# A change to a kernel

A Trainium2 kernel in raw Bass. Each change is traced through the code before it is run; then its result is given, and at the end why.

## The inputs

From the reference program:

~~~python
D_MODEL = 1024
BATCH = 1
SEQ = 512
DEPTH = 1
DEC_BATCH = 8
DEC_SEQ = 4
PAST_LEN = 2048
PAGE_SIZE = 128
SSD_HEADS = 8
SSD_HEAD_DIM = 64
SSD_INNER = SSD_HEADS * SSD_HEAD_DIM
SSD_GROUPS = 2
SSD_STATE = 128
SSD_CONV = 4
SSD_CHUNK = 128
CONV_DIM = SSD_INNER + 2 * SSD_GROUPS * SSD_STATE
ATT_HEADS = 8
ATT_HEAD_DIM = 64
ATT_INNER = ATT_HEADS * ATT_HEAD_DIM
IDX_HEADS = 8
IDX_DIM = 64
TOPK_MAX = 256
Q_BLOCK = 128
N_BUCKETS = 32
MAX_DISTANCE = 128
MEM_TOKENS = 256
MEM_HEADS = 4
MEM_HEAD_DIM = 128
MEM_INNER = MEM_HEADS * MEM_HEAD_DIM
PEER_HEADS = 8
PEER_KEYS = 128
PEER_EXPERTS = PEER_KEYS * PEER_KEYS
PEER_HALF = 128
PEER_QDIM = 2 * PEER_HALF
PEER_TOPK = 16
PEER_BLOCK = 128
MIX_WIDTH = SSD_INNER + ATT_INNER
IN_SPLITS = (SSD_INNER, CONV_DIM, SSD_HEADS, ATT_INNER, ATT_INNER, ATT_INNER, IDX_HEADS * IDX_DIM, IDX_DIM, IDX_HEADS)
IN_COLS = sum(IN_SPLITS)
ALPHA = (2.0 * DEPTH) ** 0.25
BETA = (8.0 * DEPTH) ** -0.25
LN_EPS = 1e-5
~~~

The reference program's inputs, by name, type and shape:

~~~text
x_prompt: float32 [1, 512, 1024]
mem_prompt: float32 [1, 256, 1024]
x_sample: float32 [8, 4, 1024]
cache_k: float32 [161, 128, 8, 64]
cache_v: float32 [161, 128, 8, 64]
cache_kidx: float32 [161, 128, 64]
cache_mem_k: float32 [8, 256, 4, 128]
cache_mem_v: float32 [8, 256, 4, 128]
state_ssm: float32 [8, 8, 64, 128]
state_conv: float32 [8, 3, 1024]
page_table: int32 [8, 16]
w_in: float32 [1024, 3664]
conv_w: float32 [4, 1024]
conv_b: float32 [1024]
dt_bias: float32 [8]
a_log: float32 [8]
d_skip: float32 [8]
ssd_norm_w: float32 [512]
rel_bias: float32 [32, 8]
w_out: float32 [1024, 1024]
ln1_g: float32 [1024]
ln1_b: float32 [1024]
w_cq: float32 [1024, 512]
w_ck: float32 [1024, 512]
w_cv: float32 [1024, 512]
w_co: float32 [512, 1024]
ln2_g: float32 [1024]
ln2_b: float32 [1024]
peer_wq: float32 [1024, 2048]
peer_subkeys: float32 [8, 2, 128, 128]
peer_u: float32 [16384, 1024]
peer_v: float32 [16384, 1024]
ln3_g: float32 [1024]
ln3_b: float32 [1024]
~~~

## The kernel

This version passes the check below. Parts that the changes do not touch are left out, as marked.

~~~python
import itertools
from contextlib import ExitStack
import numpy as np
import concourse.bass as bass
from concourse import mybir
F32 = mybir.dt.float32
F32R = mybir.dt.float32r
I32 = mybir.dt.int32
U32 = mybir.dt.uint32
ALU = mybir.AluOpType
ACT = mybir.ActivationFunctionType
AX_X = mybir.AxisListType.X
P = 128
D = 1024
KD = D // P
SEQ, NB, TS = 512, 8, 4
NS = NB * TS
NT = SEQ + NS
HALF = NT // 2
NTILE = SEQ // P + 1
STILE = NTILE - 1
# ... lines 22 to 28 left out
MH, MD, MEM = 4, 128, 256
PH, NKEYS, TOPK = 8, 128, 16
# ... lines 31 to 54 left out
def cols(t):
    return slice(t * P, t * P + rows(t))
class Link:
    def __init__(self, eng, own):
        self.eng, self.own, self.count = eng, own, {}
    def count_up(self, ins, sem):
        self.count[id(sem)] = self.count.get(id(sem), 0) + 1
        ins.then_inc(sem, 1)
    def __call__(self, ins, sem=None):
        sem = self.own if sem is None else sem
        self.count_up(ins, sem)
        self.eng.wait_ge(sem, self.count[id(sem)])
class Ctx:
    def __init__(self, nc, A):
        self.nc, self.A = nc, A
        self.stack, self.sems = ExitStack(), []
        self.psum = self.stack.enter_context(nc.psum_tensor("psum", [P, 8, 512], F32))
        self.bank = [self.psum[:, i] for i in range(8)]
    def pair(self, i):
        return self.psum[:, 2 * i:2 * i + 2, 0:HALF]
    def keep(self, stack, name, shape, side="left"):
        return stack.enter_context(self.nc.sbuf_tensor(name, shape, F32, side=side))
    def sem(self, name, software_dma=False):
        s = self.nc.alloc_semaphore(name)
        if not software_dma:
            self.sems.append(s)
        return s
# ... lines 82 to 161 left out
    dst, near = logit_bank(c, i), q - (NST - 2)
# ... lines 163 to 176 left out
        dst = c.bank[(2 if i < STEPS_IN_FRONT else 5) + m % 2]
# ... lines 178 to 184 left out
def key_logits(c, i):
# ... lines 186 to 189 left out
    dst, src = c.LS[:, g, q * KV_STEP:(q + 1) * KV_STEP], logit_bank(c, i)
    if q < NST - 2:
        nc.scalar.activation(dst, src[:, 0:KV_STEP], ACT.Identity, bias=c.farb[:, 0:1]).then_inc(z["logit"], 1)
    else:
        nc.scalar.activation(dst, src[:, 0:KV_STEP], ACT.Copy).then_inc(z["logit"], 1)
    if q == NST - 1:
# ... lines 196 to 198 left out
        nc.scalar.activation(c.LS[:, g, PAST:NKEY], src[:, 0:NS], ACT.Copy).then_inc(z["logit"], 1)
def stage_front(c):
    nc, A, bank = c.nc, c.A, c.bank
    RING = 3
    NROWS = (NB + 1) * (TS + 3)
    with ExitStack() as es:
        def sb(name, shape, dt=F32):
            return es.enter_context(nc.sbuf_tensor(name, shape, dt))
# ... lines 207 to 235 left out
        hT = c.key_room[:, 512:1024]
# ... lines 237 to 248 left out
        NKC, HB, HT = PAST // 512, NB // 2, H * TS
# ... lines 250 to 264 left out
        blk_in = [c.sem(f"wblk_in{i}") for i in range(RING)]
# ... lines 266 to 269 left out
        d_own, a_own = c.sem("ssd_dve"), c.sem("ssd_act")
# ... lines 271 to 293 left out
        def slot(name):
# ... lines 295 to 297 left out
        with nc.Block() as block:
            @block.sync
            def _(sp):
                def weights(i):
                    kind, j = blocks[i]
                    if i >= RING:
                        sp.wait_ge(f["filled"], last_of[blocks[i - RING]] + 1)
# ... lines 305 to 308 left out
                    sp.dma_start(wblk[:, i % RING], src).then_inc(blk_in[i % RING], 16)
# ... lines 310 to 375 left out
            def _(pe):
# ... lines 377 to 380 left out
                def project(kind, j):
                    i = blocks.index((kind, j))
                    pe.wait_ge(blk_in[i % RING], 16 * (i // RING + 1))
# ... lines 384 to 435 left out
                def memory(j):
                    i = blocks.index(("mem", j))
                    pe.wait_ge(blk_in[i % RING], 16 * (i // RING + 1))
# ... lines 439 to 517 left out
                def new_states():
# ... lines 519 to 522 left out
                    pe.wait_ge(s["xdd_ready"], NTILE)
# ... lines 524 to 543 left out
                def sample_index():
# ... lines 545 to 548 left out
                    for g in range(2):
                        for q in range(NKC + 1):
# ... lines 551 to 553 left out
                            for i in range(2):
                                pair = 2 * g + i
# ... lines 556 to 562 left out
                    pe.wait_ge(s["ynT_ev"], NTILE)
# ... lines 564 to 664 left out
            def _(act):
# ... lines 666 to 685 left out
                def gate(t):
# ... lines 687 to 691 left out
                    nc.scalar.activation(z[0:n, t], slot(name)[0:n], ACT.Silu).then_inc(f["emptied"], 1)
# ... lines 693 to 727 left out
                def turn_back(t):
                    n = rows(t)
                    act.wait_ge(s["ynT_mm"], t + 1)
                    nc.scalar.activation(c.mixedT[:, 0:4, cols(t)],
                                         bank[4][:, 0:4 * n].rearrange("p (k n) -> p k n", k=4),
                                         ACT.Copy).then_inc(s["ynT_ev"], 1)
# ... lines 734 to 751 left out
                def sample_past():
                    act.wait_ge(f["bias_st"], 16)
                    act.wait_ge(ix["sel_mm"], 1)
                    nc.scalar.activation(c.scores[:, 0:512], bank[4][:], ACT.Copy).then_inc(ix["past"], 1)
# ... lines 756 to 800 left out
                nc.scalar.activation(ssmo[:], bank[3][:].rearrange("p (k n) -> p k n", k=4),
                                     ACT.Copy).then_inc(s["ho_ev"], 1)
# ... lines 803 to 811 left out
                act.wait_ge(s["yn_ready"], NTILE)
# ... lines 813 to 1049 left out
            def _(pool):
# ... lines 1051 to 1077 left out
                for lo in (0, HD):
                    pool.dma_start(c.swapped[lo:lo + HD], c.qiT[HD - lo:P - lo, :, SEQ:NT]).then_inc(c.swap_in, 16)
# ... lines 1080 to 1099 left out
def stage_attention(c):
    nc, A, bank = c.nc, c.A, c.bank
# ... lines 1102 to 1104 left out
    NKC = PAST // 512
# ... lines 1106 to 1108 left out
    with ExitStack() as es:
        def sb(name, shape, dt=F32):
            return es.enter_context(nc.sbuf_tensor(name, shape, dt))
# ... lines 1112 to 1117 left out
        LS = c.LS
# ... lines 1119 to 1141 left out
        d_own = c.sem("att_dve")
        def slot(n):
            return kv_slot(c, n)
        NU = 4 * NST * HB
        with nc.Block() as block:
            @block.sync
            def _(sp):
# ... lines 1149 to 1151 left out
                for k in range(KD):
                    slot_user = max(n for n in range(NU) if n % KV_RING == k + 4)
                    sp.wait_ge(c.v_used, slot_user // HB - 2 * NST + 1)
                    sp.dma_start(c.G[:, k * D:(k + 1) * D], A["w_out"][:, k]).then_inc(c.w_in[k], 16)
# ... lines 1156 to 1161 left out
            def _(pe):
# ... lines 1163 to 1213 left out
                def sample_masks(g):
# ... lines 1215 to 1220 left out
                    for q in range(NKC + 1):
                        n, part = g * (NKC + 1) + q, min(q, NKC - 1)
# ... lines 1223 to 1287 left out
            def _(act):
                def attend(t, between={}):
# ... lines 1290 to 1298 left out
                    def spread(h):
# ... lines 1300 to 1303 left out
                        nc.scalar.activation(PT[:, h % 2, 0:t + 1], bank[2 + h % 2][:, 0:nk].rearrange(
                            "p (k q) -> p k q", q=P), ACT.Copy).then_inc(s["pt"], 1)
# ... lines 1306 to 1317 left out
                def turn_out(t):
                    act.wait_ge(s["attT_mm"], t + 1)
                    nc.scalar.activation(c.mixedT[:, 4:8, cols(t)], bank[2][:].rearrange("p (k q) -> p k q", k=4),
                                         ACT.Copy).then_inc(s["attT"], 1)
# ... lines 1322 to 1327 left out
                def sample_turn(g):
                    if g:
                        act.wait_ge(z["pv_mm"], g)
                    for q in range(5):
                        n = 5 * g + q
                        act.wait_ge(z["tr_mm"], n + 1)
                        if q < 4:
                            nc.scalar.activation(PTS[:, 4 * q:4 * q + 4],
                                                 bank[5 + n % 2][:].rearrange("p (k r) -> p k r", k=4),
                                                 ACT.Copy).then_inc(z["pt"], 1)
                        else:
                            nc.scalar.activation(PTS[0:NS, NPAGE], bank[5 + n % 2][0:NS, 0:P],
                                                 ACT.Copy).then_inc(z["pt"], 1)
                def sample_out(g):
                    act.wait_ge(z["ot_mm"], g + 1)
                    at = SEQ + HB * TS * g
                    nc.scalar.activation(c.mixedT[:, 4:8, at:at + HB * TS],
                                         bank[5 + 2 * g][:, 0:4 * HB * TS]
                                         .rearrange("p (k r) -> p k r", k=4), ACT.Copy).then_inc(z["ot"], 1)
# ... lines 1347 to 1362 left out
            def _(dve):
# ... lines 1364 to 1426 left out
                def mask_logits(g):
                    for q in range(NKC + 1):
# ... lines 1429 to 1431 left out
                        part = LS[:, g, q * 512:q * 512 + w]
# ... lines 1433 to 1460 left out
def layer_norm(c, link, r, mv, n, gb, out, pre, sqrt_done, count, done):
# ... lines 1462 to 1465 left out
    link(V.tensor_scalar(mv[0:n, 14:15], mv[0:n, 13:14], EPS, None, ALU.add), pre)
    link.eng.wait_ge(sqrt_done, count)
    link(V.reciprocal(mv[0:n, 15:16], mv[0:n, 14:15]))
# ... lines 1469 to 1475 stand in the diff
    last = NTILE - 1
    with ExitStack() as es:
        def sb(name, shape, dt=F32):
            return es.enter_context(nc.sbuf_tensor(name, shape, dt))
        w = c.G[:].rearrange("p (k n) -> p k n", k=KD)
# ... lines 1481 to 1504 left out
        d_own = c.sem("mm_dve")
# ... lines 1506 to 1508 left out
        with nc.Block() as block:
            @block.sync
            def _(sp):
# ... lines 1512 to 1521 left out
                for i in range(2, NTILE):
                    sp.wait_ge(s["res1"], i - 1)
                    rows_in(i)
                sp.wait_ge(s["mix"], NTILE)
# ... lines 1526 to 1529 left out
                sp.wait_ge(s["q_mm"], NTILE)
                for b in range(4, NB):
                    sp.dma_start(mvS[b], A["cmv"][b].rearrange("(k p) n -> p k n", p=P)).then_inc(s["mv_rest"], 16)
# ... lines 1533 to 1538 stand in the diff
                def mix(i):
                    if i == 1:
                        pe.wait_ge(s["res1"], 1)
                    if i >= 2:
                        pe.wait_ge(s["q_ev"], i - 1)
                    if i >= 3:
                        pe.wait_ge(s["oT"], i - 2)
                    for half in range(2):
                        for k in range(KD):
                            if i == 0 and half == 0:
                                pe.wait_ge(w_in[k], 16)
                            if i < last:
                                dst, first, end = bank[half], k == 0, k == KD - 1
                            else:
                                dst, first, end = bank[half][k % 4 * NS:(k % 4 + 1) * NS], k < 4, k >= 4
                            ins = nc.tensor.matmul(dst, c.mixedT[:, k, cols(i)], w[:, k, half * 512:(half + 1) * 512],
# ... lines 1555 to 1571 left out
                def queries(i, transposed):
# ... lines 1573 to 1576 left out
                    if i:
                        pe.wait_ge(s["q_ev"], i)
                    pe.wait_ge(s["res1"], min(i + 2, NTILE))
# ... lines 1580 to 1583 left out
                    ins.then_inc(s["q_mm"], 1)
                def queries_sample(transposed):
                    pe.wait_ge(s["tr"], transposed)
                    pe.wait_ge(s["q_ev"], last)
                    for k in range(KD):
                        ins = nc.tensor.matmul(bank[1][k % 4 * NS:(k % 4 + 1) * NS, :], c.hT[:, k, SEQ:NT], wcq[:, k],
                                               start=k < 4, stop=k >= 4)
                    ins.then_inc(s["q_mm"], 1)
# ... lines 1592 to 1596 left out
                def early_scores(j):
                    pe.wait_ge(c.wq_in[j], 16)
                    if j == 0:
                        pe.wait_ge(s["oS"], 1)
# ... lines 1601 to 1607 stand in the diff
                        pe.wait_ge(s["q_ev"], i + 1)
                    if i:
                        pe.wait_ge(s["pt"], i)
# ... lines 1611 to 1632 left out
                def transpose_sample():
                    pe.wait_ge(s["exp"], NTILE)
# ... lines 1635 to 1638 left out
                def outs_sample():
                    pe.wait_ge(s["pt"], NTILE)
# ... lines 1641 to 1657 left out
                def outs(i):
                    n = rows(i)
                    pe.wait_ge(s["pt"], i + 1)
                    pe.wait_ge(s["res1"], min(i + 3, NTILE))
# ... lines 1662 to 1668 left out
                def back(i):
# ... lines 1670 to 1675 left out
                    for half in range(2):
                        for h in range(MH):
                            dst, first, end = (bank[2 + half], h == 0, h == MH - 1) if i < last else (
# ... lines 1679 to 1713 left out
                back(last - 1)
                transpose_sample()
                outs_sample()
# ... lines 1717 to 1724 stand in the diff
                used = itertools.count(1)
                def sqrt(st, i, pre, done):
                    act.wait_ge(pre, i + 1)
# ... lines 1728 to 1732 left out
                def store_hT(i):
                    n = rows(i)
                    act.wait_ge(s["tr_mm"], next(used))
                    for half in range(2):
                        ins = nc.scalar.activation(c.hT[:, 4 * half:4 * half + 4, cols(i)],
                                                   bank[4 + half][:, 0:4 * n].rearrange("p (k n) -> p k n", k=4), ACT.Copy)
                    ins.then_inc(s["tr"], 1)
                def queries(i):
                    n = rows(i)
                    act.wait_ge(s["q_mm"], i + 1)
                    if i >= 2:
                        act.wait_ge(s["log_mm"], i - 1)
                    nc.scalar.activation(q[:, i % 2, :, 0:n], bank[1][:, 0:MH * n].rearrange("p (h n) -> p h n", h=MH),
                                         ACT.Copy).then_inc(s["q_ev"], 1)
                def exps(i):
# ... lines 1748 to 1755 left out
                    for h in range(MH):
                        if (i, h) == (last - 1, MH // 2):
                            act.wait_ge(s["q_mm"], NTILE)
                            nc.scalar.activation(qparts, bank[1][:], ACT.Copy).then_inc(s["qrow"], 1)
# ... lines 1760 to 1772 left out
                def outs(i):
# ... lines 1774 to 1777 left out
                    nc.scalar.activation(oT[:, :, 0:n], bank[0][:, 0:MH * n].rearrange("p (h n) -> p h n", h=MH),
                                         ACT.Copy).then_inc(s["oT"], 1)
# ... lines 1780 to 1784 left out
                def weights_sample():
                    act.wait_ge(s["zero"], 1)
                    act.wait_ge(s["trp_mm"], NTILE)
# ... lines 1788 to 1792 left out
                def outs_sample():
                    act.wait_ge(s["rden"], 1)
                    act.wait_ge(s["o_mm"], NTILE)
                    nc.scalar.activation(oS[:], bank[0][:], ACT.Copy, scale=rdenS[:, 0:1]).then_inc(s["oS"], 1)
                    act.wait_ge(s["fold_mm"], 1)
                    act.wait_ge(s["co_mm"], last)
                    nc.scalar.activation(oT[:, :, 0:NS], bank[1][:, 0:MH * NS].rearrange("p (h n) -> p h n", h=MH),
                                         ACT.Copy).then_inc(s["oT"], 1)
# ... lines 1801 to 1839 left out
            def _(dve):
# ... lines 1841 to 1890 left out
                rows_of = qm[:].rearrange("p b h n -> p (b h n)").rearrange("p (g x) -> p g x", g=4)
# ... lines 1892 to 1896 left out
                dve.wait_ge(s["log_mm"], NTILE)
                link(V.reduce_max(mx[:, last % 2, 0:1], bank[6][:, 0:MEM], AX_X))
                link(V.tensor_scalar(mx[:, last % 2, 0:1], mx[:, last % 2, 0:1], -SCALE, None, ALU.mult), s["max"])
                dve.wait_ge(s["exp"], NTILE)
# ... lines 1901 to 1904 left out
class Router:
# ... lines 1906 to 1914 left out
    def part(self, x, found, head, res, part):
        V, link, b = self.V, self.link, self.c.route
        i16, gi = found
        i = head % BATCH
        if part == 0:
            self.top16(b.v16[:, 0], i16[:, i, 0], x[:, 0:NKEYS])
        elif part == 1:
            self.top16(b.v16[:, 1], i16[:, i, 1], x[:, NKEYS:2 * NKEYS])
            link(V.tensor_scalar(b.cand[:, 0:TOPK], b.v16[:, 1], b.v16[:, 0, 0:1], None, ALU.add))
            link(V.tensor_tensor(b.cand[:, TOPK:NCAND].rearrange("p (a b) -> p a b", a=TOPK - 1),
                                 b.v16[:, 0, 1:TOPK].unsqueeze(2).to_broadcast([P, TOPK - 1, 8]),
                                 b.v16[:, 1, 0:8].unsqueeze(1).to_broadcast([P, TOPK - 1, 8]), ALU.add))
        else:
            self.top16(res[:, 2, head * TOPK:(head + 1) * TOPK], gi[:, i], b.cand[:])
    def head(self, x, found, head, res):
        for part in range(3):
            self.part(x, found, head, res, part)
    def convert(self, found, n):
        V, link, b = self.V, self.link, self.c.route
        i16, gi = found
        row, col, start = b.abf[:, 0:n, 0], b.abf[:, 0:n, 1], b.eq[:, 0, 0:n]
        link(V.tensor_scalar(b.ab[:, 0:n, 0], gi[:, 0:n], 3, None, ALU.logical_shift_right))
        link(V.tensor_copy(b.ab[:, 0:n, 1], gi[:, 0:n]))
        link(V.tensor_copy(b.abf[:, 0:n], b.ab[:, 0:n]))
        link(V.scalar_tensor_tensor(start, row, 2.0, row, ALU.is_ge, ALU.mult))
        link(V.scalar_tensor_tensor(col, start, -8.0, col, ALU.mult, ALU.add))
        link(V.tensor_scalar(row, row, 1.0, -1.0, ALU.max, ALU.add))
        link(V.tensor_copy(b.i16f[:, 0:n], i16[:, 0:n]))
    def pick(self, head, res):
        V, link, b, i = self.V, self.link, self.c.route, head % BATCH
        link(V.tensor_tensor(b.eq[:].rearrange("p q s n -> p (q s) n"),
                             b.abf[:, i].rearrange("p q s -> p (q s)").unsqueeze(2).to_broadcast([P, 2 * TOPK, TOPK]),
                             self.c.iota[:, 0:TOPK].unsqueeze(1).to_broadcast([P, 2 * TOPK, TOPK]), ALU.is_equal))
        link(V.tensor_tensor(b.eq[:], b.eq[:], b.i16f[:, i].unsqueeze(2).to_broadcast([P, 2, TOPK, TOPK]), ALU.mult))
        link(V.reduce_sum(res[:, 0:2, head * TOPK:(head + 1) * TOPK], b.eq[:], AX_X))
    def rows_of(self, res, first, n, out):
        V, link, b, s = self.V, self.link, self.c.route, slice(first, first + n)
        link(V.scalar_tensor_tensor(b.idf[:, 0:n], res[:, 1, s], float(NKEYS), res[:, 0, s], ALU.mult, ALU.add))
        src = b.idf[:, 0:n]
        link(V.tensor_copy(out, src.rearrange("p (g s) -> p g s", s=GS) if n == 64 else src), self.c.ids_ready)
class RouteBuffers:
    def __init__(self, c, stack):
        def sb(name, shape, dt=F32):
            return stack.enter_context(c.nc.sbuf_tensor(name, shape, dt))
        self.v16, self.cand = sb("v16", [P, 2, TOPK]), sb("cand", [P, NCAND])
        self.first, self.second, self.sample = ((sb("i16_" + n, [P, k, 2, TOPK], U32), sb("gi_" + n, [P, k, TOPK], U32))
                                                for n, k in (("first", BATCH), ("second", BATCH), ("sample", 2)))
        self.ab, self.abf = sb("ab", [P, BATCH, 2, TOPK], U32), sb("abf", [P, BATCH, 2, TOPK])
        self.i16f, self.eq = sb("i16f", [P, BATCH, 2, TOPK]), sb("eq", [P, 2, TOPK, TOPK])
        self.res = c.vecs[:, 0:3 * PH * TOPK].rearrange("p (q n) -> p q n", q=3)
        self.idf = c.vecs[:, 3 * PH * TOPK:3 * PH * TOPK + 64]
        self.SS = sb("S_sample", [P, 2, 2 * NKEYS])
BATCH = 4
ROUTED = 7
GS = 4
NG = NKEYS // GS
GR = GS + 1
def score_programs(c, room):
    nc, A, bank = c.nc, c.A, c.bank
# ... lines 1974 to 1988 stand in the diff
    h_split, d_own = c.sem("h_split"), c.sem("score_dve")
    c.h_split = h_split
    u, uH, uL = c.u, c.uH, c.uL
    def pool_scores(pool):
# ... lines 1993 to 2074 stand in the diff
            for i in range(3):
                router.part(S[:, 0, keys], b.second, h, b.res, i)
# ... lines 2077 to 2091 stand in the diff
ND = SEQ - P
GCOL = GS * ND
UNIT = 4
U_STEP = 4
# ... lines 2096 to 2103 stand in the diff
RH = 4
RB = 3
RG = 5
# ... lines 2107 to 2110 left out
STORES = 4
ACTS_BEHIND = 5
GATES_BEHIND = 7
NDOT = NG * GR
def at(r, step, base):
    return base if r is None else r * step + base
def dot_at(k):
    return (k // GS, k % GS) if k < NG * GS else (k - NG * GS, GS)
# ... lines 2119 to 2126 left out
def low_u(c, dve, n):
    dve.wait_ge(c.u_hi, n + 1)
    if n >= RU:
        dve.wait_ge(c.u_mm, n - RU + 1)
    c.nc.vector.tensor_tensor(c.uL[:, n % RU], c.u[:, n % RAW], c.uH[:, n % RU].bitcast(F32),
                              ALU.subtract).then_inc(c.u_split, 1)
def stage_activate(c):
    nc, A, bank = c.nc, c.A, c.bank
    S, hH, hL = c.S, c.hH, c.hL
    with ExitStack() as es:
        def sb(name, shape, dt=F32):
            return es.enter_context(nc.sbuf_tensor(name, shape, dt))
# ... lines 2139 to 2143 left out
        b = c.route
        gsum = sb("gsum", [P, PH])
        hot = c.hT[:].rearrange("p k n -> p (k n)")[:, 0:RH * 2 * UNIT * P].rearrange("p (r t n) -> p r t n", r=RH, n=P)
        G = c.G[:].rearrange("p (a j t) -> p a j t", a=2, t=TB)
# ... lines 2148 to 2150 left out
        d_own, hot_ready, gated, distance = c.sem("act_dve"), c.sem("hot_ready"), c.sem("hot_gated"), c.sem("hot_distance")
# ... lines 2152 to 2155 left out
        pool_scores, sp_scores, pe_scores, act_scores, dve_scores = score_programs(
            c, c.G[:])
        column = [bank[i] for i in (0, 1, 6, 7)]
# ... lines 2159 to 2165 stand in the diff
            for p in range(STILE):
                for st in range(TSTEP):
                    nc_, nd = STEP_COLS[p][st], STEP_DOTS[p][st]
                    routed, gates, first = st == (0 if p else 5), st == (0 if p else 7), st == 0 and p > 0
# ... lines 2170 to 2172 left out
                    for i in range(places):
# ... lines 2174 to 2176 left out
                        for _ in range(i * nd // places, (i + 1) * nd // places):
                            dot(k)
# ... lines 2179 to 2219 left out
        with nc.Block() as block:
            @block.sync
            def _(sp):
# ... lines 2223 to 2232 left out
                def store_gates(blk, i):
                    if i == 0:
                        sp.wait_ge(g_ev, (blk + 1) * BUNIT)
                    part = slice(i * (NG // STORES), (i + 1) * (NG // STORES))
# ... lines 2237 to 2266 left out
            def _(act):
                act_scores(act)
                def high_u(n):
# ... lines 2270 to 2272 left out
                    nc.scalar.activation(uH[:, n % RU], u[:, n % RAW], ACT.Copy).then_inc(u_hi, 1)
# ... lines 2274 to 2283 left out
                def slots_in(p):
# ... lines 2285 to 2287 left out
                    nc.scalar.activation(slot_ij.rearrange("p u q t -> p q u t"),
                                         bank[5][:, 0:2 * P].rearrange("p (q u t) -> p q u t", q=2, t=UNIT),
                                         ACT.Copy).then_inc(slots_ready, 1)
                def evict(n):
# ... lines 2292 to 2295 left out
                    nc.scalar.activation(G[:, blk % 2, :, j * UNIT:(j + 1) * UNIT],
                                         bank[2 + n % RB].rearrange("p (j t) -> p j t", t=UNIT),
                                         ACT.Copy).then_inc(g_ev, 1)
# ... lines 2299 to 2324 left out
                def flush(i):
                    if i == 0:
                        evict(NUNIT - 1)
# ... lines 2328 to 2334 stand in the diff
                def dot(k):
                    g, s = dot_at(k)
                    dve.wait_ge(c.ug_in[k % RG], 16 * (k // RG + 1))
                    if k == NG * GS:
                        dve.wait_ge(c.h_rep, 48)
                    if k:
                        dve.wait_ge(c.dot_done, k)
# ... lines 2342 to 2347 stand in the diff
                    link(V.reduce_max(gsum[:, 0:n], gm, AX_X))
                    link(V.tensor_tensor(gm, gm, gsum[:, 0:n].unsqueeze(2).to_broadcast([P, n, TOPK]),
                                         ALU.subtract), g_pre)
# ... lines 2351 to 2358 left out
                def late_picks(p, i):
                    if p > 1:
                        router.pick(BATCH + i, b.res)
                def hots(p, st, i):
# ... lines 2363 to 2367 left out
                        dve.wait_ge(g_mm, n - RH + 1)
                    made = UNIT + BY_DVE
                    V.tensor_tensor(hot[:, n % RH, 0:made], c.iota[:].unsqueeze(1).to_broadcast([P, made, P]),
# ... lines 2371 to 2386 stand in the diff
                    elif i == 3:
                        router.convert(b.second, BATCH)
                    else:
                        router.pick(i, b.res)
                def rest_of_sample(i):
                    if i < 3:
                        router.part(b.SS[:, 1], b.sample, 1, c.resS, i)
                    elif i == 3:
                        router.convert(b.sample, 2)
                    elif i < 6:
                        router.pick(i - 4, c.resS)
                    elif i == 6:
                        router.rows_of(c.resS, 0, 2 * TOPK, c.ids[:, :, GS])
# ... lines 2400 to 2407 stand in the diff
                        if st == 0 and i == 2:
                            dve.wait_ge(res_mm, p)
                        if i < 3:
                            router.part(scores_of(p + 1, st), b.first, st, b.res, i)
                        elif st % BATCH == BATCH - 1:
                            router.convert(b.first, BATCH)
                        elif st >= BATCH:
                            router.pick(st - BATCH, b.res)
                        if st == PH - 1 and i == 2:
                            router.pick(BATCH - 1, b.res)
                def columns(n):
                    if n >= AHEAD + 3:
                        low_u(c, dve, n)
                steps(columns, dot, tile_pre, nothing, late_picks, tile_gates, nothing, hots, nothing, route, nothing)
# ... lines 2422 to 2424 left out
            def _(pe):
                pe_scores(pe)
                def columns(n):
                    if n == 2:
                        pe.wait_ge(c.s_ev, 4 * PH)
                    pe.wait_ge(u_hi, n + 1)
                    if n == 0:
                        pe.wait_ge(c.h_split, 2 * KD)
# ... lines 2433 to 2458 left out
def stage_experts(c):
    nc, A, bank = c.nc, c.A, c.bank
    with ExitStack() as es:
        def sb(name, shape, dt=F32):
            return es.enter_context(nc.sbuf_tensor(name, shape, dt))
# ... lines 2464 to 2467 left out
        G, a = [c.G_group[0], G_rest[:]], [c.a_group[0], a_rest[:]]
# ... lines 2469 to 2479 left out
        d_own = c.sem("exp_dve")
# ... lines 2481 to 2495 left out
        with nc.Block() as block:
            @block.sync
            def _(sp):
                for j in range(2, GS):
                    sp.dma_start(v[j], A["v_rows"][j]).then_inc(v_in[j], 16)
                for i in range(RA):
                    sp.wait_ge(c.a_stored[i], 16 * len(range(i, NKEYS, RA)))
# ... lines 2503 to 2527 left out
                sp.wait_ge(fin["store"], 16 * NTILE)
            @block.gpsimd
            def _(pool):
                v_table = A["v_rows"].rearrange("j i d -> (j i) d")
                ids = c.ids[:].rearrange("p g s -> p (g s)")
# ... lines 2533 to 2535 left out
                nc.gpsimd.tensor_copy(idx[:, 0], ids[:, 0:GR]).then_inc(idx_now, 1)
# ... lines 2537 to 2565 left out
            def _(act):
                def body(r, b):
                    g = at(r, 2, b)
                    for j in range(GS):
# ... lines 2570 to 2572 left out
                        nc.scalar.activation(vH[:, j], v[j], ACT.Copy).then_inc(v_hi, 1)
                        if r is None and (b, j) == (0, 0):
                            nc.scalar.activation(gact[:], c.dot[:], ACT.Gelu_apprx_tanh).then_inc(gelu_done, 1)
                        act.wait_ge(w_full, n + 1)
                        nc.scalar.activation(wH[:, j], wf[:, j % 2], ACT.Copy).then_inc(w_hi, 1)
# ... lines 2578 to 2587 left out
            def _(dve):
# ... lines 2589 to 2609 left out
                def split(r, b, j):
                    n = at(r, 2, b) * GS + j
                    dve.wait_ge(v_hi, n + 1)
                    V.tensor_tensor(vL[:, j], v[j], vH[:, j].bitcast(F32), ALU.subtract).then_inc(v_split, 1)
                    dve.wait_ge(w_hi, n + 1)
                    V.tensor_tensor(wL[:, j], wf[:, j % 2], wH[:, j].bitcast(F32), ALU.subtract).then_inc(w_done, 1)
# ... lines 2616 to 2622 left out
                def body(r, b):
                    g, p = at(r, 2, b), b % 2
                    first = r is None and b == 0
# ... lines 2626 to 2654 left out
                for i, t in enumerate(FINAL):
# ... lines 2656 to 2658 left out
                    if t == 0:
                        dve.wait_ge(acc0, NG * GS + 1)
# ... lines 2661 to 2674 left out
            def _(pe):
# ... lines 2676 to 2683 left out
                def body(r, b):
                    g = at(r, 2, b)
                    if r is None and g == NG - 1:
                        for t in range(STILE - 1):
# ... lines 2688 to 2693 left out
                            if t == 0:
                                pe.wait_ge(accS, NG + 1)
# ... lines 2696 to 2709 left out
def build(nc, A, upto=99, dump=None):
    c = Ctx(nc, A)
    with c.stack, ExitStack() as right:
# ... lines 2713 to 2730 left out
        c.G = c.keep(right, "Gtile", [P, KD * D], "right")
        c.w_in = [c.sem(f"w_out_in{k}", True) for k in range(KD)]
        with ExitStack() as mid:
# ... lines 2734 to 2776 left out
            c.reset_semaphores()
            c.h = c.keep(right, "h", [P, NTILE, D], "right")
            hTs = right.enter_context(ExitStack())
# ... lines 2780 to 2785 stand in the diff
        c.ids, c.dot = c.stack.enter_context(nc.sbuf_tensor("gather_ids", [P, NG, GR], U32)), c.keep(c.stack, "dots", [P, NG, GR])
        c.ids_ready, c.dot_done, c.h_rep = c.sem("ids_ready"), c.sem("dot_done"), c.sem("h_rep")
        if dump and upto <= 6:
            return dump(c)
        c.S = c.keep(c.stack, "S", [P, STILE - 1, 2 * PH * NKEYS])
        c.acts = c.keep(c.stack, "acts", [P, RA, ND])
        c.G_group, c.a_group = [c.S[:, 0, 0:GCOL]], [c.S[:, 1, 0:GCOL].rearrange("p (j t) -> p j t", j=GS)]
        c.v_raw = [c.S[:, 2, j * D:(j + 1) * D] for j in range(2)]
        c.v_in, c.G_in = [c.sem(f"v_in{i}") for i in range(GS)], [c.sem(f"G_in{i}") for i in range(2)]
        c.u_in, c.a_stored = [c.sem(f"u_in{i}") for i in range(RAW)], [c.sem(f"a_stored{i}") for i in range(RA)]
        c.u_hi, c.u_split = c.sem("u_hi"), c.sem("u_split")
        with ExitStack() as routed:
# ... lines 2798 to 2804 stand in the diff
            c.uH, c.uL = (routed.enter_context(nc.sbuf_tensor(n, [P, RU, KD, P], F32R)) for n in ("uH", "uL"))
            stage_activate(c)
        hTs.close()
# ... lines 2808 to 2867 left out
    cut = lambda at, n: w_in[:, at:at + n]
# ... lines 2869 to 2918 left out
def kernel(**inputs):
# ... lines 2920 to 2922 left out
    arrays, A = {}, {}
    for name, a in layouts({k: np.asarray(v) for k, v in inputs.items()}).items():
        arrays[f"in_{name}"] = a
        A[name] = nc.dram_tensor(f"in_{name}", a.shape, mybir.dt.from_np(a.dtype), kind="ExternalInput").ap()
    for name, shape in OUTPUTS.items():
        A[name] = nc.dram_tensor(f"out_{name}", shape, F32, kind="ExternalOutput").ap()
    A["gates"] = nc.dram_tensor("gate_table", [NG, P, GCOL], F32, kind="Internal").ap()
# ... lines 2930 to 2933 left out
~~~

## The check

Each version is built for the chip and then run in the instruction-level simulator with its race detector on. The run must end, and the outputs must be finite and agree with the reference within bounds. A version can fail by a data race, a semaphore race, a deadlock, NaN or inf, wrong values, a read of memory that it has not written, or a refusal by the build. The simulator fills memory that was never written with NaN and refuses most reads of bytes that still belong to an earlier tile. The race detector takes semaphore waits and drains, with what follows from them, as order. Queue order serves between TensorE's matmuls and transposes, except in the row-tile case below; on another engine it does not order a compute instruction's write after an earlier compute instruction's read, whatever the distance. It also counts as data races, when nothing orders them, two engines on one PSUM bank and 32-partition quadrant, reads included; two matmuls from different row tiles of one tiling mode into one bank and quadrant; and two Pool instructions in which different Q7 cores both read or both write the same 16 partitions, the cores being counted from each operand's start partition. A wait on an engine's compute instruction covers its earlier compute instructions. Most reads of SBUF or PSUM bytes last written under another tensor's name are refused, padding included.

## Change 1, to the kernel above

~~~diff
--- before.py
+++ after.py
@@ -1469,7 +1469,9 @@
     link(V.scalar_tensor_tensor(r[0:n, :], r[0:n, :], mv[0:n, 12:13], gb[0:n, 0], ALU.subtract, ALU.mult))
     link(V.scalar_tensor_tensor(out[0:n, :], r[0:n, :], mv[0:n, 15:16], gb[0:n, 1], ALU.mult, ALU.add), done)
 WQ_RING = 3
-EARLY_Q = 2
+EARLY_Q = 3
+def q_bank(c, i):
+    return c.bank[(0, 2, 1, 3)[i % 4]]
 def stage_mix_memory(c):
     nc, A, bank = c.nc, c.A, c.bank
     mkT, mv_ = c.mkT, c.mv
@@ -1533,6 +1535,7 @@
                 sp.wait_ge(s["log_mm"], NTILE)
                 for j in range(WQ_RING):
                     sp.dma_start(c.wq[:, j], A["wq_blk"][j]).then_inc(c.wq_in[j], 16)
+                sp.dma_start(c.sk, A["subkeysT"]).then_inc(c.sk_in, 16)
             @block.tensor
             def _(pe):
                 used = itertools.count()
@@ -1601,7 +1604,7 @@
                     else:
                         pe.wait_ge(s["res2"], NTILE)
                     for k in range(KD):
-                        nc.tensor.matmul(c.pair(j)[:, 0], c.wq[:, j, k], c.hT[:, k, 0:HALF], start=k == 0,
+                        nc.tensor.matmul(q_bank(c, j)[:, 0:P], c.wq[:, j, k], c.hT[:, k, 0:P], start=k == 0,
                                          stop=k == KD - 1)
                 def logits(i):
                     if i < last:
@@ -1717,8 +1720,8 @@
                 fold_sample()
                 back(last)
                 transpose_h(last - 1, s["h2"])
-                early_scores(0)
-                early_scores(1)
+                for j in range(EARLY_Q):
+                    early_scores(j)
                 transpose_h(last, s["h2"])
             @block.scalar
             def _(act):
@@ -1974,15 +1977,16 @@
     NJ = 2 * PH
     RING = WQ_RING
     S, hH, hL = c.S, c.hH, c.hL
-    sizes = (RING * KD * P, NJ * NKEYS, 2 * NT, 2 * ROUTED * NKEYS)
+    REST = NT - P
+    sizes = (RING * KD * P, NJ * NKEYS, 2 * REST, 2 * PH * NKEYS)
     ends = list(itertools.accumulate(sizes))
     part = [room[:, end - n:end] for n, end in zip(sizes, ends)]
     wq = c.wq
-    sk = part[1].rearrange("p (j n) -> p j n", j=NJ)
+    sk, sk_in = c.sk, c.sk_in
     qp = part[2].rearrange("p (i n) -> p i n", i=2)
     S0 = part[3]
     SS = c.route.SS
-    sk_in, q_mm, q_ev = c.sem("sk_in"), c.sem("rq_mm"), c.sem("rq_ev")
+    q_mm, q_ev = c.sem("rq_mm"), c.sem("rq_ev")
     wq_in = c.wq_in
     s_mm, s_ev = c.sem("rs_mm"), c.sem("rs_ev")
     c.s_ev = s_ev
@@ -1993,82 +1997,101 @@
         for k in range(2):
             gather_u(c, pool, k)
     def sp_scores(sp):
-        for j in range(NJ):
-            if j >= RING:
-                sp.wait_ge(q_mm, j - RING + 1)
-                sp.dma_start(wq[:, j % RING], A["wq_blk"][j]).then_inc(wq_in[j % RING], 16)
-            if j == 1:
-                sp.dma_start(sk[:], A["subkeysT"]).then_inc(sk_in, 16)
-        for q in range(1, 4):
-            sp.dma_start(c.h[q * NS:(q + 1) * NS, STILE], c.h[0:NS, STILE]).then_inc(c.h_rep, 16)
+        for j in range(RING, 2 * NJ):
+            sp.wait_ge(q_mm, j - RING + 1)
+            sp.dma_start(wq[:, j % RING], A["wq_blk"][j % NJ]).then_inc(wq_in[j % RING], 16)
+            if j == NJ:
+                for q in range(1, 4):
+                    sp.dma_start(c.h[q * NS:(q + 1) * NS, STILE], c.h[0:NS, STILE]).then_inc(c.h_rep, 16)
         for n in range(RAW):
             sp.dma_start(u[:, n], A["uT"][n]).then_inc(c.u_in[n], 16)
+    def quarter_of(j):
+        return slice(j // 2 % 4 * NS, (j // 2 % 4 + 1) * NS)
     def pe_scores(pe):
-        def scores(j):
+        def first_scores(j):
             pe.wait_ge(q_ev, j + 1)
             if j == 0:
                 pe.wait_ge(sk_in, 16)
             if j >= 2:
-                pe.wait_ge(s_ev, 2 * (j - 1))
-            quarter = slice(j // 2 % 4 * NS, (j // 2 % 4 + 1) * NS)
-            for t in range(NTILE):
-                dst = bank[4 + j % 2][:, t * P:(t + 1) * P] if t < STILE else bank[6 + j % 2][quarter, 0:P]
-                ins = nc.tensor.matmul(dst, qp[:, j % 2, cols(t)], sk[:, j], start=True, stop=True)
+                pe.wait_ge(s_ev, j - 1)
+            nc.tensor.matmul(bank[4 + j % 2][:, 0:P], qp[:, j % 2, 0:P], sk[:, j],
+                             start=True, stop=True).then_inc(s_mm, 1)
+        def rest_scores(j):
+            pe.wait_ge(q_ev, NJ + j + 1)
+            pe.wait_ge(s_ev, NJ + j - 1)
+            for t in range(1, NTILE):
+                dst = bank[4 + j % 2][:, (t - 1) * P:t * P] if t < STILE else bank[6 + j % 2][quarter_of(j), 0:P]
+                ins = nc.tensor.matmul(dst, qp[:, j % 2, t * P - P:min(t * P, REST)], sk[:, j], start=True, stop=True)
             ins.then_inc(s_mm, 1)
-        for j in range(NJ):
-            pe.wait_ge(wq_in[j % RING], 16 * (j // RING + 1))
-            if j >= 2:
-                pe.wait_ge(q_ev, j - 1)
-            for q in range(1 if j < EARLY_Q else 0, 2):
+        for i in range(2 * NJ):
+            pe.wait_ge(wq_in[i % RING], 16 * (i // RING + 1))
+            if i >= 4:
+                pe.wait_ge(q_ev, i - 3)
+            tokens = slice(0, P) if i < NJ else slice(P, NT)
+            if i >= EARLY_Q:
                 for k in range(KD):
-                    ins = nc.tensor.matmul(c.pair(j % 2)[:, q], wq[:, j % RING, k],
-                                           c.hT[:, k, q * HALF:(q + 1) * HALF],
-                                           start=k == 0, stop=k == KD - 1)
-            ins.then_inc(q_mm, 1)
-            if j:
-                scores(j - 1)
-        scores(NJ - 1)
+                    ins = nc.tensor.matmul(q_bank(c, i)[:, 0:tokens.stop - tokens.start], wq[:, i % RING, k],
+                                           c.hT[:, k, tokens], start=k == 0, stop=k == KD - 1)
+                ins.then_inc(q_mm, EARLY_Q + 1 if i == EARLY_Q else 1)
+            if i > NJ:
+                rest_scores(i - NJ - 1)
+            elif i:
+                first_scores(i - 1)
+        rest_scores(NJ - 1)
     def act_scores(act):
-        def scores(j):
+        def first_scores(j):
             act.wait_ge(s_mm, j + 1)
-            if j == 2 * ROUTED:
-                act.wait_ge(h_split, 2 * KD)
-            quarter = slice(j // 2 % 4 * NS, (j // 2 % 4 + 1) * NS)
-            dst, i = (S0, j) if j < 2 * ROUTED else (c.S0_last, j - 2 * ROUTED)
-            nc.scalar.activation(dst[:, i * NKEYS:(i + 1) * NKEYS], bank[4 + j % 2][:, 0:P], ACT.Copy)
+            nc.scalar.activation(S0[:, j * NKEYS:(j + 1) * NKEYS], bank[4 + j % 2][:, 0:P], ACT.Copy).then_inc(s_ev, 1)
+        def rest_scores(j):
+            act.wait_ge(s_mm, NJ + j + 1)
+            quarter = quarter_of(j)
             nc.scalar.activation(SS[quarter, j // 8, (j % 2) * NKEYS:(j % 2 + 1) * NKEYS],
-                                 bank[6 + j % 2][quarter, 0:P], ACT.Copy).then_inc(s_ev, 1)
+                                 bank[6 + j % 2][quarter, 0:P], ACT.Copy)
             nc.scalar.activation(S[:, :, j * NKEYS:(j + 1) * NKEYS],
-                                 bank[4 + j % 2][:, P:STILE * P].rearrange("p (t n) -> p t n", t=STILE - 1),
+                                 bank[4 + j % 2][:, 0:(STILE - 1) * P].rearrange("p (t n) -> p t n", t=STILE - 1),
                                  ACT.Copy).then_inc(s_ev, 1)
-        for j in range(NJ):
-            act.wait_ge(q_mm, j + 1)
-            if j >= 2:
-                act.wait_ge(s_mm, j - 1)
-            nc.scalar.activation(qp[:, j % 2].rearrange("p (c t) -> p c t", c=2), c.pair(j % 2),
-                                 ACT.Copy).then_inc(q_ev, 1)
-            if j:
-                scores(j - 1)
-            for n in (0,) if j == NJ - 2 else range(1, AHEAD) if j == NJ - 1 else ():
+        for i in range(2 * NJ):
+            if i >= EARLY_Q:
+                act.wait_ge(q_mm, i + 1)
+            if i >= 2:
+                act.wait_ge(s_mm, i - 1)
+            n = P if i < NJ else REST
+            nc.scalar.activation(qp[:, i % 2, 0:n], q_bank(c, i)[:, 0:n], ACT.Copy).then_inc(q_ev, 1)
+            if i > NJ:
+                rest_scores(i - NJ - 1)
+            elif i:
+                first_scores(i - 1)
+            for n in (0,) if i == 2 * NJ - 2 else range(1, AHEAD) if i == 2 * NJ - 1 else ():
                 act.wait_ge(c.u_in[n], 16)
                 nc.scalar.activation(uH[:, n], u[:, n], ACT.Copy).then_inc(c.u_hi, 1)
-        scores(NJ - 1)
-    def dve_scores(dve):
+        rest_scores(NJ - 1)
+    def dve_scores(dve, dots):
         V = nc.vector
-        for k in range(KD):
+        b = c.route
+        router = Router(c, dve, Link(dve, d_own))
+        def split(k):
             V.tensor_copy(hH[:, k], c.hT[:, k, P:SEQ]).then_inc(h_split, 1)
             dve.wait_ge(h_split, 2 * k + 1)
             V.tensor_tensor(hL[:, k], c.hT[:, k, P:SEQ], hH[:, k].bitcast(F32), ALU.subtract).then_inc(h_split, 1)
+        for k in range(2):
+            split(k)
+        for h in range(PH):
+            dve.wait_ge(s_ev, 2 * (h + 1))
+            router.head(S0[:, h * 2 * NKEYS:(h + 1) * 2 * NKEYS], b.first, h, c.res0)
+            if h % BATCH == BATCH - 1:
+                router.convert(b.first, BATCH)
+                for i in range(h + 1 - BATCH, h + 1):
+                    router.pick(i, c.res0)
+                router.rows_of(c.res0, h // BATCH * 64, 64, c.ids[:, h // BATCH * NG // 2:(h // BATCH + 1) * NG // 2, 0:GS])
+        for k in range(2, KD):
+            split(k)
         dve.wait_ge(h_split, 2 * KD)
-        b = c.route
-        router = Router(c, dve, Link(dve, d_own))
         for h in range(ROUTED):
-            dve.wait_ge(s_ev, 4 * (h + 1))
+            dots(h)
+            dve.wait_ge(s_ev, NJ + 2 * (h + 1))
             keys = slice(h * 2 * NKEYS, (h + 1) * 2 * NKEYS)
-            for i in range(3):
-                router.part(S0[:, keys], b.first, h, c.res0, i)
-                if h == ROUTED - 1 and i == 1:
-                    low_u(c, dve, AHEAD)
+            if h == ROUTED - 1:
+                low_u(c, dve, AHEAD)
             if h == ROUTED - 2:
                 for n in range(AHEAD):
                     low_u(c, dve, n)
@@ -2077,15 +2100,11 @@
                 if h == ROUTED - 1 and i != 1:
                     low_u(c, dve, AHEAD + 1 + i // 2)
             if h == BATCH - 1:
-                router.convert(b.first, BATCH)
-                for i in range(BATCH):
-                    router.pick(i, c.res0)
-                router.rows_of(c.res0, 0, 64, c.ids[:, 0:NG // 2, 0:GS])
                 router.convert(b.second, BATCH)
                 for i in range(BATCH):
                     router.pick(i, b.res)
                 router.head(SS[:, 0], b.sample, 0, c.resS)
-        dve.wait_ge(s_ev, 4 * PH)
+        dve.wait_ge(s_ev, 2 * NJ)
     return pool_scores, sp_scores, pe_scores, act_scores, dve_scores
 TB = 32
 NTB = (SEQ - P) // TB
@@ -2096,8 +2115,9 @@
 TSTEP = P // (UNIT * U_STEP)
 LEAD = 4
 STEP_COLS = ((2,) * 7 + (1,), (9, 4, 4, 4, 4, 3, 4, 3), (9, 5, 4, 4, 5, 4, 4, 5), (9, 3, 3, 2, 3, 3, 2, 3))
-STEP_DOTS = ((0, 0, 1, 1, 1, 2, 2, 2), (13, 4, 3, 3, 3, 3, 4, 3), (8,) + (5,) * 7, (7, 6, 7, 8, 7, 7, 8, 8))
-TAIL_DOTS = (3, 3, 3, 2, 2, 1)
+SCORE_DOTS = (3, 3, 3, 4, 4, 4, 3)
+STEP_DOTS = ((3, 3, 3, 4, 4, 4, 4, 3), (10, 3, 2, 3, 2, 3, 2, 3), (7, 4, 3, 4, 3, 4, 3, 4), (6, 5, 5, 5, 5, 5, 5, 4))
+TAIL_DOTS = (3, 2, 1, 1, 1, 0)
 RAW = 4
 RU = 4
 AHEAD = 3
@@ -2159,7 +2179,7 @@
         def gates_of(p):
             return c.res0[:, 2] if p == 0 else b.res[:, 2] if p < STILE else c.resS[:, 2]
         def steps(columns, dot, tile_pre, gates_out, late_picks, tile_gates, slots_in, hots, unit, route, flush):
-            n = k = 0
+            n, k = 0, sum(SCORE_DOTS)
             for n in range(LEAD):
                 columns(n)
             n = LEAD
@@ -2328,7 +2348,6 @@
                 steps(columns, nothing, nothing, gates_out, nothing, nothing, slots_in, nothing, unit, nothing, flush)
             @block.vector
             def _(dve):
-                dve_scores(dve)
                 V = nc.vector
                 link = Link(dve, d_own)
                 router = Router(c, dve, link)
@@ -2342,6 +2361,10 @@
                     V.tensor_tensor_reduce(out=c.ug[:, k % RG], in0=c.ug[:, k % RG], in1=c.h[:, STILE if s == GS else 0],
                                            scale=1.0, scalar=0.0, op0=ALU.mult, op1=ALU.add,
                                            accum_out=c.dot[:, g, s:s + 1]).then_inc(c.dot_done, 1)
+                def dots_beside(h):
+                    for k in range(sum(SCORE_DOTS[:h]), sum(SCORE_DOTS[:h + 1])):
+                        dot(k)
+                dve_scores(dve, dots_beside)
                 def tile_pre(p):
                     gm = gates_of(p).rearrange("p (h s) -> p h s", s=TOPK)
                     n = gm.shape[1]
@@ -2371,16 +2394,7 @@
                                     slot_ij[:, j].rearrange("p q t -> p (q t)")[:, 0:made].unsqueeze(2)
                                     .to_broadcast([P, made, P]), ALU.is_equal).then_inc(hot_ready, 1)
                 def scores_of(t, h):
-                    return c.S0_last if t == 0 else S[:, t - 1, h * 2 * NKEYS:(h + 1) * 2 * NKEYS]
-                def rest_of_first(i):
-                    if i < 3:
-                        router.part(scores_of(0, ROUTED), b.first, ROUTED, c.res0, i)
-                    elif i == 3:
-                        router.convert(b.first, BATCH)
-                    elif i < 8:
-                        router.pick(i, c.res0)
-                    else:
-                        router.rows_of(c.res0, 64, 64, c.ids[:, NG // 2:NG, 0:GS])
+                    return S[:, t - 1, h * 2 * NKEYS:(h + 1) * 2 * NKEYS]
                 def rest_of_second(i):
                     if i < 3:
                         router.part(scores_of(1, ROUTED), b.second, ROUTED, b.res, i)
@@ -2400,8 +2414,8 @@
                 def route(p, st, i):
                     if p == 0:
                         slot = st * U_STEP + i
-                        for k in range(slot * 17 // 32, (slot + 1) * 17 // 32):
-                            rest_of_first(k) if k < 9 else rest_of_second(k - 9)
+                        for k in range(slot * 8 // 32, (slot + 1) * 8 // 32):
+                            rest_of_second(k)
                     elif p == STILE - 1:
                         rest_of_sample(st * U_STEP + i)
                     else:
@@ -2780,6 +2794,8 @@
             c.hT = c.keep(hTs, "hT", [P, KD, NT], "right")
             c.wq = c.G[:, 0:WQ_RING * KD * P].rearrange("p (i k n) -> p i k n", i=WQ_RING, k=KD)
             c.wq_in = [c.sem(f"wq_in{i}") for i in range(WQ_RING)]
+            c.sk = c.G[:, WQ_RING * KD * P:WQ_RING * KD * P + 2 * PH * NKEYS].rearrange("p (j n) -> p j n", j=2 * PH)
+            c.sk_in = c.sem("sk_in")
             stage_mix_memory(c)
         memory.close()
         c.res0, c.resS = c.keep(c.stack, "res_first", [P, 3, PH * TOPK]), c.keep(c.stack, "res_sample", [P, 3, 2 * TOPK])
@@ -2798,7 +2814,6 @@
             c.route = RouteBuffers(c, routed)
             c.hH = routed.enter_context(nc.sbuf_tensor("hH", [P, KD, ND], F32R))
             c.hL = routed.enter_context(nc.sbuf_tensor("hL", [P, KD, ND], F32R))
-            c.S0_last = c.hT[:].rearrange("p k n -> p (k n)")[:, KD * NT - 2 * NKEYS:KD * NT]
             c.ug = c.keep(routed, "u_gather", [P, RG, D])
             c.ug_in = [c.sem(f"ug_in{i}", True) for i in range(RG)]
             c.u = c.keep(routed, "u_raw", [P, RAW, KD, P])
~~~

### Trace

1. Hunks in order.
   - Hunk 1: EARLY_Q goes from 2 to 3, and `q_bank` maps i to banks 0, 2, 1, 3.
   - SP in the mix stage: loads `c.sk` on `c.sk_in`.
   - `early_scores(j)`: writes `q_bank(c, j)[:, 0:P]` from tokens 0 to 127, for j = 0, 1, 2.
   - `score_programs` sizes: `qp` becomes 2*REST columns and `S0` 2*PH*NKEYS. `sk` and `sk_in` come from `c`; `q_mm` and `q_ev` stay local.
   - sp/pe/act/dve scores: two passes of 16 over the weights, touching `q_mm`, `q_ev`, `s_mm`, `s_ev`, `wq_in` and banks 0 to 7. Tile 0 is routed wholly inside `dve_scores`, with dots beside the later heads.
   - Constants: SCORE_DOTS, STEP_DOTS, TAIL_DOTS, and k starting at sum(SCORE_DOTS).
   - Vector block: `dve_scores` is called later, with `dots_beside`. `rest_of_first` and `S0_last` go.
   - `build`: creates `c.sk` in `c.G` and `c.sk_in`.

2. Early bank use. j = 0 writes bank 0 after `pe.wait_ge(s["oS"], 1)`, which is raised by the ACT copy out of bank[0]. j = 1 and j = 2 write banks 2 and 1 after `pe.wait_ge(s["res2"], NTILE)`. Could bank 1 still be read by ACT's `oT[:, :, 0:NS]` copy? By its name `res2` at NTILE follows the last `back`, which needs that copy's result in `oT`; the wait lines inside `back` are left out. The printed order of the program agrees with this, and nothing printed contradicts it.

3. `c.sk` space. `c.wq` covers columns 0 to 3071 of `c.G`, as 3*8*128 = 3072. `c.sk` covers 3072 to 5119, `qp` adds 2*416 = 832 and ends at 5952, and `S0` adds 2048 and ends at 8000. G has 8*1024 = 8192 columns, so the parts fit. The DMA comes after `sp.wait_ge(s["log_mm"], NTILE)`. Which sample operands live in G columns 3072 to 5119 at that moment is decided in lines 1481 to 1504 and 1526 to 1529, which are left out, so nothing is concluded there. PE reads `sk` only after `pe.wait_ge(sk_in, 16)`, under the same tensor.

4. The weight ring at the start of the score stage, run by hand, with RING = WQ_RING = 3 and EARLY_Q = 3. The mix stage loads `c.wq[:, 0..2]`, so wq_in[0], wq_in[1] and wq_in[2] stand at 16 each.
   - PE i = 0: `pe.wait_ge(wq_in[i % RING], 16 * (i // RING + 1))` asks wq_in[0] >= 16 and passes. `if i >= EARLY_Q:` is false, so no matmul runs and no increment is made. i = 0 has no scores.
   - PE i = 1: wq_in[1] >= 16 passes, again with no matmul. `first_scores(0)` waits q_ev >= 1 and sk_in >= 16.
   - PE i = 2: wq_in[2] >= 16 passes, with no matmul. `first_scores(1)` waits q_ev >= 2.
   - PE i = 3: the wait is wq_in[0] >= 16*(3//3 + 1) = 32.

5. Can ACT feed those first trips? `if i >= EARLY_Q: act.wait_ge(q_mm, i + 1)` skips q_mm for i = 0, 1, 2. i = 0 copies bank 0 and makes q_ev 1; i = 1 copies bank 2 and makes it 2, then waits s_mm >= 1 in `first_scores(0)`. PE supplies that at its i = 1. i = 2 waits s_mm >= 1 and makes q_ev 3. Then `first_scores(1)` waits s_mm >= 2, which PE supplies at its i = 2. So PE reaches i = 3, and ACT at i = 3 waits q_mm >= 4.

6. Who raises wq_in[0] to 32? Only the SP load of j = 3: `for j in range(RING, 2 * NJ): sp.wait_ge(q_mm, j - RING + 1)`. For j = 3 that wait is q_mm >= 1, and the DMA with `.then_inc(wq_in[j % RING], 16)` stands behind it.

7. Who raises q_mm to 1? The sole printed increment is `ins.then_inc(q_mm, EARLY_Q + 1 if i == EARLY_Q else 1)`. Its indentation places it inside `if i >= EARLY_Q:`, so it first fires at i = 3, by 4, on the last of the eight matmuls that follow the wait wq_in[0] >= 32. Could `early_scores` raise it? Its matmul carries no `then_inc`, and `def logits(i)` follows directly. The semaphore is also created only in `score_programs` (`q_mm, q_ev = c.sem("rq_mm"), c.sem("rq_ev")`), which `stage_activate` calls after the mix stage.

8. The cycle is therefore closed. PE at i = 3 waits for SP's second load of slot 0, and SP waits for q_mm >= 1, which comes only after PE's i = 3 matmuls. In the old program, trips 0 and 1 each ran a half (`for q in range(1 if j < EARLY_Q else 0, 2)`) and incremented q_mm by one. Slot 0 was therefore released at trip 0, and the load for j = 3 could start. With no matmul left in trips 0 to 2 that release is gone. EARLY_Q equals RING, so no preloaded slot remains for trip 3. The stall does not depend on timing.

9. Could the stall be relieved by DVE or Pool? Neither increments q_mm or wq_in in the printed lines. DVE waits s_ev >= 2 for head 0, which `first_scores(0)` and `first_scores(1)` do supply. For head 1 it waits s_ev >= 4, which needs `first_scores(3)`, after PE's i = 4. DVE stalls as well.

10. The increment by 4 on a matmul. The Trainium skill's key constraints say compute semaphores go up by 1. It does not say whether a larger step is refused at build, so this is a lesser possibility of an earlier refusal.

11. Remaining counts. s_ev ends at 16 + 16 = 32, matching `4 * PH` in `columns` and `2 * NJ` in DVE. Dots: 24 + 28 + 28 + 32 + 40 + 8 = 160 = NDOT (32*5). The second pass's scores wait q_ev >= NJ + j + 1, which ACT's trip NJ + j supplies. `rest_scores` writes three 128-wide tiles (384 columns) in bank 4 or 5 and the sample in a quadrant of bank 6 or 7, after s_ev >= NJ + j - 1, so the eviction of rest j - 2 is covered.

12. `S0` reads against the later gate writes into G. All eight heads of tile 0 are now read inside `dve_scores`. Gate evictions need hots, which DVE produces afterwards, so `hot_ready` covers those reads. Removing `S0_last` leaves no printed reader.

13. Weighing. The wait cycle in steps 6 to 8 is met on every schedule, at the fourth weight block of the score stage. A refusal of the step-4 increment, or a conflict in the hidden layout of G, is possible but unsupported by printed lines. The forecast is that the kernel stops with PE waiting on wq_in[0] and SP on q_mm.

Verdict before the run: it deadlocks (chance of passing: 3 in 100).

### Result

The version deadlocked.

~~~text
DeadlockException: Deadlock detected!
simulate(): machine quiescent with 49 timeline(s) still parked — deadlock:
  core 0 I-11063: parked on SemWait { wait: SyncWait { sync_type: semaphore, id: 183, ant_name: Some("rq_mm"), wait_mode: sem_ge_imm, wait_value: Some(1), wait_reg: None }, receive_overhead_ns: 0 }
  core 0 I-11705: parked on SemWait { wait: SyncWait { sync_type: semaphore, id: 142, ant_name: Some("ids_ready"), wait_mode: sem_ge_imm, wait_value: Some(1), wait_reg: None }, receive_overhead_ns: 8 }
  core 0 I-12509: parked on SemWait { wait: SyncWait { sync_type: semaphore, id: 183, ant_name: Some("rq_mm"), wait_mode: sem_ge_imm, wait_value: Some(4), wait_reg: None }, receive_overhead_ns: 4 }
  core 0 I-14656: parked on SemWait { wait: SyncWait { sync_type: semaphore, id: 186, ant_name: Some("rs_ev"), wait_mode: sem_ge_imm, wait_value: Some(4), wait_reg: None }, receive_overhead_ns: 7 }
[cut]
~~~

## Trying a fix

Steps 4 to 8 found this fault. `rq_mm` at 1 is SP's wait before load 3, and `rq_mm` at 4 is ACT's at trip 3; `rs_ev` at 4 and `ids_ready` at 1 only follow. The cut list shows no PE line. SP's first three reloads can wait on a count that exists before trip 3: `q_ev`.

~~~diff
--- before.py
+++ after.py
@@ -1999,5 +1999,5 @@
     def sp_scores(sp):
         for j in range(RING, 2 * NJ):
-            sp.wait_ge(q_mm, j - RING + 1)
+            sp.wait_ge(q_ev if j < RING + EARLY_Q else q_mm, j - RING + 1)
             sp.dma_start(wq[:, j % RING], A["wq_blk"][j % NJ]).then_inc(wq_in[j % RING], 16)
             if j == NJ:
~~~

ACT's trips 0 to 2 raise `q_ev` to 3 without `q_mm`, so loads 3 to 5 can start; from load 6 the wait is `q_mm` at 4, as the step at trip 3 supplies. ACT's copies come after the early matmuls, likely through the last transposes, so the reuse is ordered. The main risk was hidden by the stall: Pool's left-out gathers must feed 24 dots inside `dve_scores`, while `steps` now starts at 24. The layout of G is a smaller one. Chance of passing: 66 in 100.

The patched version passed the check.

The passing run confirms that `q_ev` breaks the cycle (not run on a chip) and that the left-out Pool gathers feed the early dots. It cures the fault and keeps the whole change. Only load 3's wait needs a count that exists before trip 3, not all of the first three reloads: trip 3 raises `q_mm` to 4, which would meet the unpatched waits of loads 4 and 5 for 2 and 3. The patch orders somewhat more than the reuse of the slots needs: load 5 waits for ScalarE's trip 2, which needs `first_scores(0)`. No other printed reload needs mending.

## Why change 1 failed

If a ring's reload waits on a count, that count must be able to rise without that reload. Before the change, each of the first three trips still ran matmuls on its own preloaded slot and raised `q_mm`, so every reload had such a count.

By the code, no other printed instruction raises `q_mm`, so a chip would hang too. The Trainium skill's page on debugging hangs lists unsatisfiable semaphore waits as a cause.

The trace in hindsight. The forecast before the run was right, by its true cause; steps 6 to 8 decided it. The recounts hold: G ends at 3072 + 2048 + 832 + 2048 = 8000 of 8192 columns, and dots are 24 + 28 + 28 + 32 + 40 + 8 = 160. The deadlocked run settles step 10's doubt about the build: the program reached the simulator with the step of 4, and the patched version keeps it. Its pass also leaves no fault reported for step 3's layout doubt. Step 2's `res2` order and step 12's `hot_ready` cover rest on left-out lines.

To carry over. When work that releases a ring's slots is moved ahead of the ring's loop, check that each reload's wait can still be met by an increment that does not itself need that reload.
